# A change to a kernel

A Trainium2 kernel in raw Bass. Each change is traced through the code before it is run; then its result is given, and at the end why.

## The inputs

From the reference program:

~~~python
D_MODEL = 1024
BATCH = 1
SEQ = 256
DEPTH = 1
D_MIX = D_MODEL
D_CONV = D_MIX // 2
CONV_GROUPS = 8
D_GLA = D_MIX - D_CONV
GLA_HEADS = 4
HEAD_V = D_GLA // GLA_HEADS
HEAD_K = HEAD_V // 2
D_GLA_K = GLA_HEADS * HEAD_K
GATE_RANK = 16
GATE_NORMALIZER = 16.0
CHUNK = 64
D_FF = 2816
CONV_WIDTH = 3
EPS = 1e-6
SPLIT_SIZES = (D_CONV, D_CONV, D_CONV,
               D_GLA_K, D_GLA_K, D_GLA, D_GLA,
               GATE_RANK, GATE_RANK)
D_IN = sum(SPLIT_SIZES)
QBLK = 128
P_DIM = 256
MLA_HEADS = 8
Q_LORA = 256
KV_LORA = 128
NOPE_D = 64
ROPE_D = 32
V_D = 64
ROPE_THETA = 10000.0
ML_HEADS = 4
ML_HD = 128
ML_W = ML_HEADS * ML_HD
CONV_K = 4
MIX_W = MLA_HEADS * V_D + ML_W
IN_W = Q_LORA + KV_LORA + ROPE_D + ML_W + ML_W + ML_HEADS + ML_HEADS
N_GROUPS = 4
EXPERTS_PER_GROUP = 8
N_EXPERTS = N_GROUPS * EXPERTS_PER_GROUP
TOP_K = 2
D_EXPERT = 256
MOE_BLK = 128
_drawn_inputs = setup_inputs
def setup_inputs(seed=0):
    out = dict(first_inputs(seed))
    for name, value in second_inputs(seed + 1).items():
        if name != "x":
            out[name + "_2"] = value
    return out
def setup_inputs(seed=0):
    import zlib
    import numpy as np
    out = dict(_drawn_inputs(seed))
    spreads = {}
    factors = {'gate_bias_fwd': 2.871,
     'gate_bias_bwd': 2.804,
     'q_norm_g_2': 8.0,
     'kv_norm_g_2': 7.984,
     'conv_b_2': 3.882,
     'b_igate_2': 64.0,
     'mh_norm_g_2': 13.791,
     'ml_skip_2': 24.863,
     'b_router_group_2': 64.0,
     'b_router_expert_2': 42.057,
     'norm_ple_g_2': 64.0,
     'norm_ffn_g_2': 6.189}
    for name, (base, spread) in spreads.items():
        noise = np.random.default_rng([zlib.crc32(name.encode()), seed]).standard_normal(out[name].shape)
        drawn = base * np.exp(spread * noise) if base else spread * noise
        out[name] = jnp.asarray(drawn.astype(out[name].dtype))
    for name, factor in factors.items():
        out[name] = (out[name] * factor).astype(out[name].dtype)
    return out
~~~

## The kernel

This version passes the check below. Parts that the changes do not touch are left out, as marked.

~~~python
from contextlib import ExitStack
import numpy as np
import concourse.bass as bass
from concourse import mybir
F32 = mybir.dt.float32
F32R = mybir.dt.float32r
BF16 = mybir.dt.bfloat16
I32 = mybir.dt.int32
ALU = mybir.AluOpType
ACT = mybir.ActivationFunctionType
AX = mybir.AxisListType.X
P = 128
SEQ = 256
TB = SEQ // P
D = 1024
KD = D // P
# ... lines 17 to 23 left out
NT = D_FF // P
NPAIR = NT // 2
# ... lines 26 to 34 left out
N_EXP, N_GRP, EPG, F_EXP = 32, 4, 8, 256
COLS = 4
# ... lines 37 to 39 left out
UPC, DNC = 4, 2
CPG = UPC + DNC
NCHUNK = NGRP8 * CPG
UNIT = 4096
# ... lines 44 to 49 left out
        ("conv_b_2", 4), ("mh_norm_g_2", 4), ("ml_skip_2", 4), ("norm_ffn_g_2", 8), ("norm_ple_g_2", 8))
def build(nc, a, out):
    with ExitStack() as ctx:
        sems = {}
# ... lines 54 to 60 stand in the diff
            "pe_route": (("oT_done", 2), ("hmT_done", 2), ("pT_done", 1), ("y2_done", 2), ("logits_done", 2), ("rank_done", 1),
# ... lines 62 to 68 stand in the diff
                         ("skip_ready", 4), ("e_ready", 6), ("pT_ready", 1)),
            "dve_mix1": (("z_ready", 2), ("rest_half", 1), ("cum_ready", 1), ("qk_ready", 6), ("PT_ready", 4),
                         ("m_ready", 2), ("conv_a", 9), ("ya_ready", 1), ("oms_ready", 1), ("on_ready", 2),
# ... lines 72 to 84 left out
        def at(name, n):
            return n + shared[name][1] if name in shared else n
        def sig(name):
            name = shared[name][0] if name in shared else name
            if name not in sems:
                sems[name] = ctx.enter_context(nc.semaphore(name))
            return sems[name]
        def sb(name, shape, dt=F32):
            return ctx.enter_context(nc.sbuf_tensor(name, shape, dt))
        ps = ctx.enter_context(nc.psum_tensor("ps", [P, 8, 512], F32))
        x_tok = sb("x_tok", [P, TB, D])
        hh_at = -(-nc.sbuf_base // 32) * 32
# ... lines 97 to 103 left out
        junk = sb("junk", [P, D])
        gbc_at = -(-nc.sbuf_base // 32) * 32
        gbc = sb("gbc", [P, D])
        ident = sb("ident", [P, P])
        ones = sb("ones", [P, P])
        zb_at = -(-nc.sbuf_base // 32) * 32
        zb = sb("zb", [P, 512], BF16)
# ... lines 111 to 118 left out
        arena_at = -(-nc.sbuf_base // 32) * 32
        NAR = 19072 - (arena_at // 4 + 19072) % 8
# ... lines 121 to 124 left out
        def rounded(name, base, word, n):
            return nc.alloc_sbuf_tensor_at(name, [P, n], F32R, offset=base + 4 * word).ap()
# ... lines 127 to 137 left out
        def v3(t, a_):
            return t.rearrange("p (a b) -> p a b", a=a_)
# ... lines 140 to 157 left out
        Q_IN = off[0]
# ... lines 159 to 168 left out
        gup = take(256)
        rmask = take(512)
        kot = cum.rearrange("p d t -> p (d t)").rearrange("p (b d j c) -> p b d j c", b=2, d=2, j=2)
# ... lines 172 to 178 stand in the diff
        wr = v3(take(288), KD)
        brt = take(36)
        bif = take(8)
# ... lines 182 to 195 left out
        frow3 = hh[0:44, TB * D:TB * D + 3 * P].rearrange("r (t c) -> r t c", t=3)
        FRONT = NAR - 4 * UNIT
# ... lines 198 to 203 left out
        KEEP = off[0]
        assert (arena_at // 4 + KEEP) % 8 == 0
        w_up_parts = rounded("w_up_parts", arena_at, KEEP, 8192).rearrange("p (c part k n) -> p c part k n", c=4, part=2, k=KD)
        w_up_hl = [w_up_parts[:, :, part] for part in range(2)]
        uact_hl = [v4(t, 2, 2) for t in split_pair("uact", arena_at, KEEP + 8192, 1024)]
        hT_hl = [v3(t, KD) for t in split_pair("hT", W_at, 0, 2048)]
        w_dn_hl = [v3(t, 2) for t in split_pair("w_down", W_at, UNIT, 2048)]
        last_dn = [[t[:, 2 * i].rearrange("p k n -> p (k n)") for i in range(2)] for t in w_up_hl]
# ... lines 212 to 323 left out
        RAW = (2, 3, 0, 5)
        HIGH = (1, 4)
        PANEL_DONE = (("k_done", 1), ("v_done", 2), ("gc_done", 2), ("gv_done", 2), ("gb_done", 2), ("go_done", 2), ("y_done", 2))
        dense_low = [rounded(f"dense_low{s}", W_at, s * UNIT, UNIT) for s in RAW]
# ... lines 328 to 354 left out
        def panel_hl(n):
            return [t.rearrange("p (k n) -> p k n", k=KD) for t in (dense_high[n % 2], dense_low[n % 4])]
# ... lines 357 to 580 left out
        def _(act):
# ... lines 582 to 587 left out
            def norm(r, halves=range(TB)):
                for b in halves:
                    if r == 0:
                        act.wait_ge(sig(f"x{b}_landed"), 16)
                    else:
                        act.wait_ge(sig("x_ready"), 2 * (r - 1) + b + 1)
                    link(act.activation(junk[:], x_tok[:, b, :], ACT.Square, scale=D ** -0.5,
# ... lines 595 to 599 left out
            def hand_over(r, b):
                n = 2 * r + b
                for h in range(2):
                    if h == 0:
                        act.wait_ge(sig("y_done"), n + 1)
                    else:
                        act.wait_ge(sig("yg_ready"), 2 * n + 1)
                    act.activation(junk[:, 512 * h:512 * h + 512], ps[:, 4 + 2 * b + h, :], ACT.Square, scale=D ** -0.5,
                                   accum_out=stat[:, 60 + h:61 + h]).then_inc(sig("ysq_ready"), 1)
# ... lines 609 to 616 stand in the diff
                    act.activation(junk[:, 512 * h:512 * h + 512], x_tok[:, b, 512 * h:512 * h + 512], ACT.Square, scale=D ** -0.5,
                                   accum_out=stat[:, 62 + h:63 + h]).then_inc(sig("xhsq_ready"), 1)
                act.wait_ge(sig("xms_ready"), n + 1)
                act.activation(stat[:, c + 2:c + 3], stat[:, c:c + 1], ACT.Sqrt).then_inc(sig("std_ready"), 1)
                act.wait_ge(sig("rstd_ready"), n + 1)
                act.mul(hn[:, b, 512:D], x_tok[:, b, 512:D], stat[:, c + 2:c + 3]).then_inc(sig("hn_half"), 1)
            def round_h(j):
                b, h = divmod(j, 2)
                act.wait_ge(sig("hT_ready"), 4 + j + 1)
                o = (slice(None), slice(4 * h, 4 * h + 4), slice(b * P, b * P + P))
                act.copy(hT_hl[0][o], hT[o]).then_inc(sig("hT_high"), 1)
# ... lines 628 to 630 left out
            for j in range(4):
                b, h = divmod(j, 2)
                act.wait_ge(sig("hT_ready"), j + 1)
                o = (slice(None), slice(4 * h, 4 * h + 4), slice(b * P, b * P + P))
                act.copy(h1[0][o], hT[o]).then_inc(sig("h1_high"), 1)
            def round_panel(n, chunks=range(4)):
# ... lines 637 to 639 left out
                for c in chunks:
                    act.copy(piece(panel_hl(n)[0], n, c), piece(panel(n), n, c)).then_inc(sig("dense_high"), 1)
            round_panel(0)
            act.wait_ge(sig("lr_done"), at("lr_done", 1))
            act.copy(lr[0:48], ps[0:48, 2, 0:SEQ]).then_inc(sig("lr_ready"), 1)
# ... lines 645 to 652 left out
            act.copy(kT, ps[:, 6, :]).then_inc(sig("k_ready"), 1)
            round_panel(2)
            for b in range(TB):
                act.wait_ge(sig("v_done"), at("v_done", b + 1))
                act.copy(v_tok[:, b, :], ps[:, (7, 2)[b], :]).then_inc(sig("v_ready"), 1)
# ... lines 658 to 664 left out
            for h in range(2):
                act.wait_ge(sig("gc_done"), at("gc_done", h + 1))
                act.copy(gcT[:, 2 * h:2 * h + 2, :], ps[:, 3 + h, :]).then_inc(sig("gc_ready"), 1)
            round_panel(4)
            for b in range(TB):
                act.wait_ge(sig("kot_done"), at("kot_done", b + 1))
                act.copy(kot[:, b], ps[:, b, :]).then_inc(sig("kot_ready"), 1)
            round_panel(5)
            for h in range(2):
                act.wait_ge(sig("gb_done"), at("gb_done", h + 1))
                act.copy(gbT[:, 2 * h:2 * h + 2, :], ps[:, 2 + h, :]).then_inc(sig("gb_ready"), 1)
            round_panel(6, (0, 1))
            act.wait_ge(sig("o_done"), at("o_done", 2))
            act.activation(osq, ps[:, 6:8, :], ACT.Square).then_inc(sig("osq_ready"), 1)
            act.wait_ge(sig("ya_ready"), at("ya_ready", 1))
            act.copy(y1[0][:, 0:4, :], yT[:, 0:4, :]).then_inc(sig("y1_high"), 1)
            act.wait_ge(sig("oms_ready"), at("oms_ready", 1))
            act.activation(stat[:, 28:36], stat[:, 20:28], ACT.Sqrt, scale=1.0 / P, bias=epsc[:]).then_inc(sig("ostd_ready"), 1)
            round_panel(6, (2, 3))
            for h in range(2):
                act.wait_ge(sig("go_done"), at("go_done", h + 1))
                act.activation(sgo[:, 2 * h:2 * h + 2, :], ps[:, 4 + h, :], ACT.Silu).then_inc(sig("sgo_ready"), 1)
            act.activation(small[:, 45:46], epsc[:], ACT.Sqrt).then_inc(sig("table_ready"), 1)
            act.dma_start(gbc[:], a["norm_mix_post"][0:1, :].broadcast_to([P, D])).then_inc(sig("gbc_landed"), 16)
            round_panel(7, (0, 1))
            for b in range(TB):
                act.wait_ge(sig("yb_ready"), at("yb_ready", b + 1))
                o = (slice(None), slice(4, 8), slice(b * P, b * P + P))
                act.copy(y1[0][o], yT[o]).then_inc(sig("y1_high"), 1)
            round_panel(7, (2, 3))
            def split_up(p, q, h, chunks=range(4)):
                act.wait_ge(sig(f"up_landed{q}"), h * 32 + 32)
                for c in chunks:
                    i, g = divmod(c, 2)
# ... lines 699 to 710 stand in the diff
                act.wait_ge(sig("up_used"), p * 4 + 4)
                act.wait_ge(sig("cw_ready"), p + 1)
                if not (isinstance(p, int) and p == 0):
                    act.wait_ge(sig("uact_ready"), p)
                for g, c in ((0, cgt[q]), (1, cvt[q])):
                    for i in range(2):
                        w = cwp[q][:, 6 * g + 3 * i + 1:6 * g + 3 * i + 2]
                        act.activation(c[:, i, :], ps[:, 2 * q + i, 256 * g:256 * g + 256], ACT.Copy,
                                       scale=w).then_inc(sig("centre_done"), 1)
                act.wait_ge(sig(f"down_landed{q}"), h * 16 + 16)
                for i in range(2):
                    if not (isinstance(p, int) and p == 0):
                        act.wait_ge(sig("down_used"), p * 2 + i)
                    act.copy(w_dn_hl[0][:, i], DN[q][:, i]).then_inc(sig("down_high"), 1)
                act.wait_ge(sig("tap_done"), p * 8 + 9)
# ... lines 726 to 734 stand in the diff
            conv_mlp(NPAIR - 2, 1, NPAIR // 2 - 1)
            p = NPAIR - 1
# ... lines 737 to 749 stand in the diff
                act.copy(uact_hl[0][:, 0, i], uact[0][:, i]).then_inc(sig("uact_high"), 1)
            act.activation(small[:, 46:47], epsc[:], ACT.Sqrt).then_inc(sig("table_ready"), 1)
            for b in range(TB):
                hand_over(1, b)
            for j in range(4):
                b, h = divmod(j, 2)
                act.wait_ge(sig("hT_ready"), 8 + j + 1)
                o = (slice(None), slice(4 * h, 4 * h + 4), slice(b * P, b * P + P))
                act.copy(h1[0][o], hT[o]).then_inc(sig("hT_high"), 1)
            act.wait_ge(sig("xm_landed"), 16)
            for c in range(4):
                act.copy(proj_high[:, c], PAN[0][:, :, c * P:c * P + P]).then_inc(sig("dense_high"), 1)
            def round_out(parts):
                for h, q in parts:
# ... lines 764 to 766 left out
                    act.copy(wo_part(h, q), PAN[4 + h][:, 2 * q:2 * q + 2, :]).then_inc(sig("dense_high"), 1)
# ... lines 768 to 780 left out
            for h in range(2):
                act.wait_ge(sig("xm_done"), at("xm_done", h + 1))
                for c in (2 * h, 2 * h + 1):
                    act.copy(proj_high[:, c], PAN[1][:, :, c * P:c * P + P]).then_inc(sig("dense_high"), 1)
                act.copy(xmT[:, 2 * h:2 * h + 2, 3:259], v3(ps[:, 6 + h, :], 2)).then_inc(sig("xm_ready"), 1)
# ... lines 786 to 797 left out
            for hp in range(4):
                act.wait_ge(sig("ka_done"), at("ka_done", hp + 1))
                act.copy(kTa[0:64, 2 * hp:2 * hp + 2, :], v3(ps[0:64, 4 + hp, :], 2)).then_inc(sig("kn_ready"), 1)
            for b in range(TB):
                act.wait_ge(sig("v2_done"), at("v2_done", b + 1))
                act.copy(v2[:, b, :, 0:VD], v3(ps[:, b, :], A_HEADS)).then_inc(sig("v2_ready"), 1)
            round_out(WO_PARTS[5:6])
            for h in range(2):
                act.wait_ge(sig("mq_done"), at("mq_done", h + 1))
                act.copy(mqT[:, 2 * h:2 * h + 2, :], v3(ps[:, 2 + h, :], 2)).then_inc(sig("mq_ready"), 1)
# ... lines 808 to 816 left out
            for b in range(TB):
                act.wait_ge(sig("mv_done"), at("mv_done", b + 1))
                act.copy(vext[:, b, :, 0:128], v3(ps[:, 4 + b, :], 4)).then_inc(sig("mv_ready"), 1)
            act.wait_ge(sig("nt_done"), at("nt_done", 1))
            act.wait_ge(sig("sel_built"), 5)
            for r in (0, 64):
                act.copy(nm[r:r + A_HEADS], ps[r:r + A_HEADS, 7, 0:256]).then_inc(sig("nm_high"), 1)
# ... lines 824 to 829 left out
            for b in range(TB):
                act.wait_ge(sig("oT_done"), at("oT_done", b + 1))
                act.copy(h1[0][:, 0:4, b * P:(b + 1) * P], v3(ps[:, b, :], 4)).then_inc(sig("y1_high"), 1)
# ... lines 833 to 835 left out
            for b in range(TB):
                act.wait_ge(sig("ym_ready"), at("ym_ready", b + 1))
                act.copy(h1[0][:, 4:8, b * P:(b + 1) * P], hT[:, 4:8, b * P:(b + 1) * P]).then_inc(sig("y1_high"), 1)
            act.wait_ge(sig("pT_done"), at("pT_done", 1))
            act.copy(pT, v3(ps[:, 0, :], 2)).then_inc(sig("pT_ready"), 1)
# ... lines 841 to 850 left out
            for name in ("sg_ready", "ypa_ready", "ypb_ready", "aT_ready"):
                act.sem_inc(sig(name), 1)
            def act_step(n):
# ... lines 854 to 856 left out
                act.copy(aT, v3(ps[:, 3, 0:256], 2)).then_inc(sig("aT_ready"), 1)
                act.wait_ge(sig("downw_used"), n * DNC + 2 * DNC)
                act.copy(Yp[:, 1, :], ps[:, 2, :]).then_inc(sig("ypb_ready"), 1)
                act.copy(Yp[:, 0, :], ps[:, 3, :]).then_inc(sig("ypa_ready"), 1)
# ... lines 861 to 867 left out
            def last_weight():
                act.wait_ge(sig("moe_done"), 2)
                act.dma_start(gbc[:], a["final_norm_g_2"].rearrange("(a n) -> a n", a=1).broadcast_to([P, D])).then_inc(sig("gbc_landed"), 16)
            def round_gate(pieces):
                for n in pieces:
# ... lines 873 to 875 left out
                    act.copy(wpg_high[h][:, 2 * q:2 * q + 2, :], wpg[h][:, 2 * q:2 * q + 2, :]).then_inc(sig("dense_high"), 1)
            def round_hp(js):
                for j in js:
                    b, h = divmod(j, 2)
                    o = (slice(None), slice(4 * h, 4 * h + 4), slice(b * P, b * P + P))
                    act.wait_ge(sig("hT_ready"), 4 * 4 + j + 1)
                    act.copy(hpT[0][o], hT[o]).then_inc(sig("y1_high"), 1)
# ... lines 883 to 893 left out
            def squares_ple(b):
                act.wait_ge(sig("x_ready"), 2 * 3 + b + 1)
# ... lines 896 to 902 left out
            for b in range(TB):
                act.wait_ge(sig("moe_done"), b + 1)
                act.copy(x_tok[:, b, 512:D], ps[:, 5 + 2 * b, :]).then_inc(sig("xs_ready"), 1)
# ... lines 906 to 926 left out
        def _(dve):
# ... lines 928 to 940 left out
            for j in range(4):
                b, h = divmod(j, 2)
                dve.wait_ge(sig("hT_done"), j + 1)
                dve.tensor_tensor(hT[:, 4 * h:4 * h + 4, b * P:(b + 1) * P], ps[:, j, :].rearrange("p (k t) -> p k t", k=4),
                                  par_c("norm_mix_pre", 4 * h, 4).unsqueeze(2).broadcast_to([P, 4, P]),
                                  ALU.mult).then_inc(sig("hT_ready"), 1)
# ... lines 947 to 951 left out
            def turn_out(r, gain, j):
                b, h = divmod(j, 2)
                bank = (j, j + 2 * b)[r == 2]
                dve.wait_ge(sig("hT_done"), 4 * r + j + 1)
                dve.tensor_tensor(hT[:, 4 * h:4 * h + 4, b * P:(b + 1) * P], v3(ps[:, bank, :], 4),
                                  par_c(gain, 4 * h, 4).unsqueeze(2).broadcast_to([P, 4, P]), ALU.mult).then_inc(sig("hT_ready"), 1)
            def hand_over(r, gain):
                dve.wait_ge(sig("gbc_landed"), 16 * (r + 1))
                for b in range(TB):
                    n = 2 * r + b
                    dve.wait_ge(sig("y_done"), n + 1)
                    for h in (1, 0):
                        if h == 0:
                            dve.wait_ge(sig("ysq_ready"), 2 * n + 1)
                        dve.tensor_tensor(hn[:, b, 512 * h:512 * h + 512], ps[:, 4 + 2 * b + h, :], gbc[:, 512 * h:512 * h + 512],
                                          ALU.mult).then_inc(sig("yg_ready"), 1)
# ... lines 968 to 974 stand in the diff
                    dve.wait_ge(sig("ystd_ready"), n + 1)
                    link(dve.reciprocal(ry, ry))
                    dve.wait_ge(sig("yg_ready"), 2 * n + 2)
# ... lines 978 to 980 left out
                    dve.wait_ge(sig("xh_ready"), 2 * n + 2)
                    dve.sem_inc(sig("x_ready"), 1)
                    c = 4 * (r + 1) + b
# ... lines 984 to 998 stand in the diff
                dve.wait_ge(sig("hT_high"), j + 1)
                dve.tensor_tensor(hT_hl[1][o], hT[o], hT_hl[0][o].bitcast(F32), ALU.subtract).then_inc(sig("hT_low"), 1)
            for j in range(4):
                b, h = divmod(j, 2)
# ... lines 1003 to 1005 left out
            def remainder(n, chunks=range(4)):
                for c in chunks:
                    dve.wait_ge(sig("dense_high"), 4 * n + c + 1)
                    dve.tensor_tensor(piece(panel_hl(n)[1], n, c), piece(panel(n), n, c),
                                      piece(panel_hl(n)[0], n, c).bitcast(F32), ALU.subtract).then_inc(sig("dense_low"), 1)
            remainder(0)
            remainder(1)
            for d, name in enumerate(("gate_bias_fwd", "gate_bias_bwd")):
                dve.wait_ge(sig("pre_done"), at("pre_done", d + 1))
                dve.tensor_tensor(v3(zz[:, d, :], 2), v3(ps[:, 4 + d, :], 2),
                                  par_c(name, 0, 2).unsqueeze(2).broadcast_to([P, 2, SEQ]), ALU.add).then_inc(sig("z_ready"), 1)
# ... lines 1017 to 1031 left out
            dve.sem_inc(sig("rest_ready"), 1)
# ... lines 1033 to 1057 left out
            for k in range(3):
# ... lines 1059 to 1070 left out
                dve.sem_inc(sig("S_ready"), 1)
# ... lines 1072 to 1088 left out
            dve.wait_ge(sig("osq_ready"), at("osq_ready", 1))
            dve.tensor_reduce(stat[:, 20:28], v3(osq.rearrange("p a t -> p (a t)"), 8), AX, ALU.add).then_inc(sig("oms_ready"), 1)
            dve.wait_ge(sig("y1_high"), 1)
            dve.tensor_tensor(y1[1][:, 0:4, :], yT[:, 0:4, :], y1[0][:, 0:4, :].bitcast(F32), ALU.subtract).then_inc(sig("y1_low"), 1)
            dve.wait_ge(sig("ostd_ready"), at("ostd_ready", 1))
            link(dve.reciprocal(stat[:, 28:36], stat[:, 28:36]))
            for b in range(TB):
                dve.tensor_tensor(on[:, b, :].rearrange("p (j h c) -> p h j c", j=2, h=2), o_ps(b),
                                  v4(stat[:, 28:36], 2, 2)[:, :, b, :].unsqueeze(3).broadcast_to([P, 2, 2, P]),
                                  ALU.mult).then_inc(sig("on_ready"), 1)
            remainder(6, (2, 3))
            dve.wait_ge(sig("sgo_ready"), at("sgo_ready", 2))
            for b in range(TB):
                dve.wait_ge(sig("onT_done"), at("onT_done", b + 1))
# ... lines 1103 to 1105 left out
            for b in range(TB):
                o = (slice(None), slice(4, 8), slice(b * P, b * P + P))
                dve.wait_ge(sig("y1_high"), b + 2)
                dve.tensor_tensor(y1[1][o], yT[o], y1[0][o].bitcast(F32), ALU.subtract).then_inc(sig("y1_low"), 1)
            remainder(7, (2, 3))
            def split_up(p, q, chunks=range(4)):
                for c in chunks:
                    i, g = divmod(c, 2)
# ... lines 1114 to 1123 stand in the diff
                if not (isinstance(p, int) and p == 0):
                    dve.wait_ge(sig("tap_done"), p * 8 + 1)
                dve.tensor_copy(cwp[q], cw[:, bass.ds(p * 12, 12)]).then_inc(sig("cw_ready"), 1)
                dve.wait_ge(sig("centre_done"), p * 4 + 4)
                dve.wait_ge(sig("cw_ready"), p + 1)
                for side in range(2):
                    for g, c in ((0, cgt[q]), (1, cvt[q])):
                        for i in range(2):
                            w = cwp[q][:, 6 * g + 3 * i + 2 * side:6 * g + 3 * i + 2 * side + 1]
                            u = ps[:, 2 * q + i, 256 * g:256 * g + 256]
                            if side == 0:
                                o, s = c[:, i, 1:256], u[:, 0:255]
                            else:
                                o, s = c[:, i, 0:255], u[:, 1:256]
                            dve.scalar_tensor_tensor(o, s, w, o, ALU.mult, ALU.add).then_inc(sig("tap_done"), 1)
                    dve.wait_ge(sig("tap_done"), p * 8 + 5 + 4 * side)
                for i in range(2):
                    dve.wait_ge(sig("down_high"), p * 2 + i + 1)
                    dve.tensor_tensor(w_dn_hl[1][:, i], DN[q][:, i], w_dn_hl[0][:, i].bitcast(F32),
                                      ALU.subtract).then_inc(sig("down_low"), 1)
                dve.wait_ge(sig("gact_ready"), p + 1)
                dve.tensor_tensor(uact[q], gact[q], cvt[q], ALU.mult).then_inc(sig("uact_ready"), 1)
                dve.wait_ge(sig("uact_ready"), p + 2)
                dve.wait_ge(sig("uact_high"), p + 1)
                dve.tensor_tensor(uact_hl[1][:, q], uact[q], uact_hl[0][:, q].bitcast(F32), ALU.subtract)\
                   .then_inc(sig("uact_low"), 1)
# ... lines 1150 to 1156 stand in the diff
                conv_mlp(i * 2 + 2, 0, i + 1)
            conv_mlp(NPAIR - 2, 1, NPAIR // 2 - 1)
            p = NPAIR - 1
# ... lines 1160 to 1168 stand in the diff
                        w = cwp[0][:, 6 * g + 3 * i + 2 * side:6 * g + 3 * i + 2 * side + 1]
                        u = ps[:, i, 256 * g:256 * g + 256]
                        if side == 0:
                            o, s = c[:, i, 1:256], u[:, 0:255]
                        else:
# ... lines 1174 to 1179 stand in the diff
                dve.wait_ge(sig("uact_high"), p + 1 + i)
                dve.tensor_tensor(uact_hl[1][:, 0, i], uact[0][:, i], uact_hl[0][:, 0, i].bitcast(F32), ALU.subtract)\
                   .then_inc(sig("uact_low"), 1)
            hand_over(1, "norm_mix_g_2")
            for j in range(4):
                b, h = divmod(j, 2)
                o = (slice(None), slice(4 * h, 4 * h + 4), slice(b * P, b * P + P))
                dve.wait_ge(sig("hT_high"), 4 + j + 1)
                dve.tensor_tensor(h1[1][o], hT[o], h1[0][o].bitcast(F32), ALU.subtract).then_inc(sig("hT_low"), 1)
            def lower_xm(c):
                o = (slice(None), slice(None), slice(c * P, c * P + P))
                dve.wait_ge(sig("dense_high"), 32 + c + 1)
                dve.tensor_tensor(xm_low[o], PAN[0][o], proj_high[:, c].bitcast(F32), ALU.subtract).then_inc(sig("dense_low"), 1)
# ... lines 1193 to 1200 left out
            each = quarter.unsqueeze(1).broadcast_to([P, TB, 2, ROPE // 2])
            link(dve.tensor_copy(ptk, pos.bitcast(I32)))
            link(dve.tensor_tensor(ang, ptk.unsqueeze(2).unsqueeze(3).broadcast_to([P, TB, 2, ROPE // 2]),
                                   invf.unsqueeze(1).unsqueeze(1).broadcast_to([P, TB, 2, ROPE // 2]), ALU.mult))
# ... lines 1205 to 1210 left out
            dve.sem_inc(sig("ang_ready"), 1)
# ... lines 1212 to 1232 left out
            for n, op in ((0, ALU.subtract), (1, ALU.add)):
                dve.tensor_tensor(krt.rearrange("p b (d n c) -> p b d n c", d=2, n=2)[:, :, :, n, :],
                                  kro[0][:, :, n:n + 1, :].broadcast_to([P] + half),
                                  kro[1][:, :, n:n + 1, :].broadcast_to([P] + half), op).then_inc(sig("gk_ready"), 1)
# ... lines 1237 to 1284 left out
            dve.sem_inc(sig("warg_all"), 1)
# ... lines 1286 to 1334 left out
                dve.tensor_tensor(h1[1][o], src, h1[0][o].bitcast(F32), ALU.subtract).then_inc(sig("y1_low"), 1)
# ... lines 1336 to 1502 left out
                    dve.tensor_tensor(hpT[1][o], hT[o], hpT[0][o].bitcast(F32), ALU.subtract).then_inc(sig("y1_low"), 1)
# ... lines 1504 to 1511 left out
                dve.tensor_copy(x_tok[:, b, 0:512], ps[:, 4 + 2 * b, :]).then_inc(sig("x_ready"), 1)
# ... lines 1513 to 1541 left out
        def _(pe):
            def keep_busy(bank, n):
                for _ in range(n):
                    pe.matmul(ps[:, bank, :], zb[:, 0:P], zb[:], start=True, stop=True, skip_group_check=True)
# ... lines 1546 to 1555 left out
            def turn_h(r, b):
                for h in range(2):
                    j = 2 * b + h
                    bank = (j, j + 2 * b)[r == 2]
                    if h == 0:
                        pe.wait_ge(sig("hn_ready"), 2 * r + b + 1)
                    else:
                        pe.wait_ge(sig("hn_half"), 2 * (r - 1) + b + 1)
                    for k in range(4):
                        last = pe.transpose(ps[:, bank, k * P:(k + 1) * P], hn[:, b, (4 * h + k) * P:(4 * h + k + 1) * P], ident[:])
                    last.then_inc(sig("hT_done"), 1)
            def product(o, lhs, rhs, first, last_k):
                pe.matmul(o, lhs[0], rhs[0], start=first, stop=False, skip_group_check=True)
                pe.matmul(o, lhs[0], rhs[1], start=False, stop=False, skip_group_check=True)
                return pe.matmul(o, lhs[1], rhs[0], start=False, stop=last_k, skip_group_check=True)
            def project_T(n, tile, bank, signal):
                for i in range(2):
                    pe.wait_ge(sig("dense_low"), 4 * n + tile + i + 1)
# ... lines 1574 to 1584 left out
            pe.wait_ge(sig("hT_ready"), 4)
# ... lines 1586 to 1600 left out
            for b in range(TB):
                for k in range(KD):
                    pe.wait_ge(sig("dense_low"), 4 + k // 2 + 1)
# ... lines 1604 to 1648 left out
            for b in range(TB):
                for h in range(HEADS):
                    j, hh = divmod(h, 2)
                    o = 256 * b + P * j
                    pe.matmul(ps[:, 6 + hh, o:o + P], PT[:, b, h, :], v_tok[:, b, h * P:(h + 1) * P],
                              start=(j == 0), stop=False, skip_group_check=True)
                for c in (2 * b, 2 * b + 1):
                    r = 64 * (c % 2)
                    for d in range(2):
# ... lines 1658 to 1660 left out
                        for h in range(HEADS):
                            j, hh = divmod(h, 2)
                            o = 256 * b + P * j
                            last = pe.matmul(ps[r:r + 64, 6 + hh, o:o + P],
                                             q_in[64 * hh:64 * hh + 64, d, 256 * j + c * CH:256 * j + (c + 1) * CH],
                                             S_st[64 * hh:64 * hh + 64, 3 * d + k, j, :],
                                             start=False, stop=True, skip_group_check=True)
                last.then_inc(sig("o_done"), 1)
            project(5, "go", (4, 5), (("m_ready", 2), ("m_ready", 2)))
            for b in range(TB):
                pe.wait_ge(sig("on_ready"), at("on_ready", b + 1))
                for h in range(HEADS):
                    last = pe.transpose(ps[:, b, h * P:(h + 1) * P], on[:, b, h * P:(h + 1) * P], ident[:])
# ... lines 1674 to 1713 stand in the diff
                pe.wait_ge(sig("uact_low"), p + 1)
                for i in range(2):
                    pe.wait_ge(sig("down_low"), p * 2 + i + 1)
                    for b in range(TB):
                        for half in range(2):
                            last = product(ps[:, 4 + 2 * b + half, :], [t[:, q, i, b * P:(b + 1) * P] for t in uact_hl],
# ... lines 1720 to 1747 stand in the diff
            pe.wait_ge(sig("c_done"), at("c_done", 2))
            pe.sem_inc(sig("a2_used"), 1)
            def tiles(low, banks, ready, base, signal):
                for h in range(2):
                    for i in range(2):
                        c = 2 * h + i
                        pe.wait_ge(sig(ready), base + c + 1)
                        for k in range(KD):
                            last = product(ps[:, banks[h], 256 * i:256 * i + 256], [proj_high[:, c, k, :], low[:, k, c * P:c * P + P]],
                                           [t[:, k, :] for t in h1], k == 0, k == KD - 1)
                    last.then_inc(sig(signal), 1)
            pe.wait_ge(sig("hT_low"), 8)
            tiles(xm_low, (6, 7), "dense_low", 32, "xm_done")
            pe.wait_ge(sig("cn_ready"), at("cn_ready", 4))
            for b in range(TB):
                for k in range(3):
                    last = pe.transpose(ps[:, b, k * P:(k + 1) * P], cn[:, b, k * P:(k + 1) * P], ident[:])
                last.then_inc(sig("cT_done"), 1)
            pe.wait_ge(sig("gk_ready"), at("gk_ready", 4))
            for b in range(TB):
                for n, t in ((0, krt), (1, trig)):
                    pe.matmul(ps[64:128, 4, 256 * n + b * P:256 * n + (b + 1) * P], t[:, b, :], ident[:], start=True, stop=True)
# ... lines 1770 to 1776 left out
            pe.sem_inc(sig("zw_used"), 1)
# ... lines 1778 to 1814 left out
            pe.sem_inc(sig("uq_used"), 1)
# ... lines 1816 to 1862 left out
            def turned_scores(n):
# ... lines 1864 to 1870 left out
                for hh in range(heads):
                    pe.matmul(o[:, hh, :], v3(selr, A_HEADS)[0:72, h + hh, :], nm[0:72, kb * P:SEQ], start=(hh == 0), stop=False,
                              skip_group_check=True)
                pe.matmul(o[:, :, 0:CH], mrow[0:1, 0:P], mrow[0:1, P:P + CH * heads], start=False, stop=False, skip_group_check=True)
                for hh in range(heads):
                    last = pe.matmul(o[:, hh, :], kTa[:, h + hh, kb * P:(kb + 1) * P], qTa[:, h + hh, kb * P:SEQ], start=False, stop=True,
                                     skip_group_check=True)
                last.then_inc(sig("st_done"), 1)
            def attend(n):
# ... lines 1880 to 1884 left out
                for kb in range(b + 1):
                    for hh in range(4):
                        h = 4 * hq + hh
                        e = EB[:, h, :] if kb else EA[:, h, b * P:(b + 1) * P]
                        last = pe.matmul(o[:, hh, :], e, v2[:, kb, h, :], start=(kb == 0 and hh == 0), stop=(kb == b),
                                         skip_group_check=True)
# ... lines 1891 to 1980 left out
            def set_sum(b, half):
                if half == 0:
                    pe.wait_ge(sig("x_ready"), 4 + b + 1)
                return pe.matmul(ps[:, 4 + 2 * b + half, :], ident[:], x_tok[:, b, 512 * half:512 * half + 512], start=True, stop=False,
                                 skip_group_check=True)
# ... lines 1986 to 2135 left out
def kernel(**inputs):
# ... lines 2137 to 2144 left out
    up = _np.concatenate([_np.asarray(inputs[name])[0] for name in ("w_gate_e_2", "w_up_e_2")], axis=2)
    up = up.reshape(NGRP8, COLS, UPC, 2, P, 2 * F_EXP).transpose(0, 2, 4, 1, 3, 5).reshape(NGRP8, UPC, P, UNIT)
    down = _np.asarray(inputs["w_down_e_2"])[0].reshape(NGRP8, COLS, DNC, P, D).transpose(0, 2, 3, 1, 4).reshape(NGRP8, DNC, P, UNIT)
# ... lines 2148 to 2164 left out
~~~

## The check

Each version is built for the chip and then run in the instruction-level simulator with its race detector on. The run must end, and the outputs must be finite and agree with the reference within bounds. A version can fail by a data race, a semaphore race, a deadlock, NaN or inf, wrong values, a read of memory that it has not written, or a refusal by the build. The simulator fills memory that was never written with NaN and refuses most reads of bytes that still belong to an earlier tile. The race detector takes semaphore waits and drains, with what follows from them, as order. Queue order serves between TensorE's matmuls and transposes, except in the row-tile case below; on another engine it does not order a compute instruction's write after an earlier compute instruction's read, whatever the distance. It also counts as data races, when nothing orders them, two engines on one PSUM bank and 32-partition quadrant, reads included; two matmuls from different row tiles of one tiling mode into one bank and quadrant; and two Pool instructions in which different Q7 cores both read or both write the same 16 partitions, the cores being counted from each operand's start partition. A wait on an engine's compute instruction covers its earlier compute instructions. Most reads of SBUF or PSUM bytes last written under another tensor's name are refused, padding included.

## Change 1, to the kernel above

~~~diff
--- before.py
+++ after.py
@@ -54,7 +54,7 @@
         STEPS = {
             "pe_mix1": (("lr_done", 1), ("q_done", 1), ("pre_done", 2), ("k_done", 1), ("v_done", 2), ("gc_done", 2),
                         ("scores_done", 4), ("kot_done", 2), ("gv_done", 2), ("kv_done", 3), ("gb_done", 2),
-                        ("o_done", 2), ("go_done", 2), ("onT_done", 2)),
+                        ("o_done", 2), ("go_done", 2), ("onT_done", 2), ("u_done", 3), ("u_turned", 1)),
             "pe_mix2": (("c_done", 2), ("xm_done", 2), ("cT_done", 2), ("turned_done", 1), ("z2_done", 2),
                         ("gT_done", 1), ("negM_done", 2), ("qa_done", 4), ("ka_done", 4), ("v2_done", 2),
                         ("mq_done", 2), ("sa_done", 6), ("mk_done", 2), ("mv_done", 2), ("nt_done", 1)),
@@ -62,7 +62,7 @@
                          ("pw_done", 4)),
             "act_mix1": (("lr_ready", 1), ("q_ready", 1), ("ln_ready", 1), ("k_ready", 1), ("v_ready", 2),
                          ("exp_ready", 4), ("gc_ready", 2), ("kot_ready", 2), ("gb_ready", 2),
-                         ("osq_ready", 1), ("ostd_ready", 1), ("sgo_ready", 2)),
+                         ("osq_ready", 1), ("ostd_ready", 1), ("sgo_ready", 2), ("uc_ready", 3)),
             "act_mix2": (("cs_ready", 1), ("cstd_ready", 1), ("gln_ready", 1), ("xm_ready", 2), ("sz_ready", 2),
                          ("xc_ready", 4), ("qn_ready", 4), ("kn_ready", 4), ("v2_ready", 2), ("mq_ready", 2),
                          ("floor_ready", 1), ("wexp_ready", 4), ("mk_ready", 2), ("mv_ready", 2), ("nm_high", 2),
@@ -172,7 +172,7 @@
         PT = la.rearrange("p d t -> p (d t)").rearrange("p (b h i) -> p b h i", b=2, h=4)
         osq = E2
         h1 = [v3(rounded("h1_high", junk_at, 0, 2 * D), KD), v3(rounded("h1_low", hh_at, 0, 2 * D), KD)]
-        y1 = [v3(rounded("y1_high", arena_at, Q_IN, 2 * D), KD), v3(rounded("y1_low", hh_at, 2 * D, 2 * D), KD)]
+        y1 = [v3(rounded("y1_high", arena_at, NAR - UNIT, 2 * D), KD), v3(rounded("y1_low", hh_at, 2 * D, 2 * D), KD)]
         off[0] = 0
         iot = take(SEQ + CAP)
         ustrict = take(P)
@@ -609,8 +609,6 @@
                 act.wait_ge(sig("yms_ready"), n + 1)
                 act.activation(stat[:, 42 + 4 * r + b:43 + 4 * r + b], stat[:, 40 + 4 * r + b:41 + 4 * r + b], ACT.Sqrt)\
                    .then_inc(sig("ystd_ready"), 1)
-                if b == 1 and r == 0:
-                    round_h(0)
                 c = 4 * (r + 1) + b
                 for h in range(2):
                     act.wait_ge(sig("xh_ready"), 2 * n + h + 1)
@@ -699,12 +697,25 @@
                     if not (isinstance(p, int) and p == 0):
                         act.wait_ge(sig("up_used"), p * 4 + c - 3)
                     act.copy(w_up_hl[0][:, c], U[q][:, :, g, i * P:(i + 1) * P]).then_inc(sig("up_high"), 1)
-            split_up(0, 0, 0, (0, 1))
+            split_up(0, 0, 0)
             for b in range(TB):
                 hand_over(0, b)
-            act.dma_start(gbc[:], a["norm_ffn_post"][0:1, :].broadcast_to([P, D])).then_inc(sig("gbc_landed"), 16)
-            for j in range(1, 4):
-                round_h(j)
+                if b == 1:
+                    act.dma_start(gbc[:], a["norm_ffn_post"][0:1, :].broadcast_to([P, D])).then_inc(sig("gbc_landed"), 16)
+                else:
+                    round_h(0)
+                    round_h(1)
+            def copy_up(n, b, c0, c1):
+                act.wait_ge(sig("u_done"), at("u_done", n))
+                act.copy(junk[:, 512 * b + c0 * P:512 * b + c1 * P], ps[:, 4 + b, c0 * P:c1 * P]).then_inc(sig("uc_ready"), 1)
+            copy_up(1, 0, 0, 4)
+            round_h(2)
+            round_h(3)
+            copy_up(2, 1, 0, 2)
+            split_up(1, 1, 0, (0, 1))
+            copy_up(3, 1, 2, 4)
+            split_up(1, 1, 0, (2, 3))
+            act.wait_ge(sig("u_turned"), at("u_turned", 1))
             def conv_mlp(p, q, h, more=True):
                 if more:
                     split_up(p + 1, 1 - q, h + q)
@@ -726,9 +737,7 @@
                 act.activation(gact[q], cgt[q], ACT.Silu).then_inc(sig("gact_ready"), 1)
                 act.wait_ge(sig("uact_ready"), p + 2)
                 act.copy(uact_hl[0][:, q], uact[q]).then_inc(sig("uact_high"), 1)
-            act.wait_ge(sig("x_ready"), 2)
-            split_up(0, 0, 0, (2, 3))
-            conv_mlp(0, 0, 0)
+            conv_mlp(0, 0, 0, False)
             with act.Fori(0, NPAIR // 2 - 1) as i:
                 conv_mlp(i * 2 + 1, 1, i)
                 conv_mlp(i * 2 + 2, 0, i + 1)
@@ -737,13 +746,17 @@
             act.wait_ge(sig("cw_ready"), p + 1)
             act.wait_ge(sig("uact_ready"), p)
             act.wait_ge(sig("down_landed0"), (NPAIR // 2) * 16 + 16)
-            for i in range(2):
+            def last_down(i):
                 act.wait_ge(sig("up_used"), p * 4 + 2 * i + 1)
                 act.copy(last_dn[0][i], DN[0][:, i]).then_inc(sig("down_high"), 1)
+            last_down(0)
+            for i in range(2):
                 act.wait_ge(sig("up_used"), p * 4 + 2 * i + 2)
                 for g, c in ((0, cgt[0]), (1, cvt[0])):
                     w = cwp[0][:, 6 * g + 3 * i + 1:6 * g + 3 * i + 2]
                     act.activation(c[:, i, :], ps[:, i, 256 * g:256 * g + 256], ACT.Copy, scale=w).then_inc(sig("centre_done"), 1)
+                if i == 0:
+                    last_down(1)
                 act.wait_ge(sig("tap_done"), p * 8 + 5 + 4 * i)
                 act.activation(gact[0][:, i], cgt[0][:, i], ACT.Silu).then_inc(sig("gact_ready"), 1)
                 act.wait_ge(sig("uact_ready"), p + 2 + i)
@@ -968,7 +981,7 @@
                     dve.wait_ge(sig("ysq_ready"), 2 * n + 2)
                     dve.scalar_tensor_tensor(stat[:, 40 + 4 * r + b:41 + 4 * r + b], stat[:, 60:61], EPS, stat[:, 61:62], ALU.add,
                                              ALU.add).then_inc(sig("yms_ready"), 1)
-                    if b == 1:
+                    if b == 1 and r == 1:
                         turn_out(r + 1, gain, 0)
                         turn_out(r + 1, gain, 1)
                     ry = stat[:, 42 + 4 * r + b:43 + 4 * r + b]
@@ -984,15 +997,19 @@
                     dve.wait_ge(sig("xhsq_ready"), 2 * n + 2)
                     dve.scalar_tensor_tensor(stat[:, c:c + 1], stat[:, 62:63], EPS, stat[:, 63:64], ALU.add,
                                              ALU.add).then_inc(sig("xms_ready"), 1)
-                    if b == 1 and r == 0:
-                        lower_h(0)
                     dve.wait_ge(sig("std_ready"), 2 * (r + 1) + b + 1)
                     dve.reciprocal(stat[:, c + 2:c + 3], stat[:, c + 2:c + 3]).then_inc(sig("rstd_ready"), 1)
                     dve.wait_ge(sig("rstd_ready"), n + 1)
                     dve.tensor_scalar(hn[:, b, 0:512], x_tok[:, b, 0:512], stat[:, c + 2:c + 3], None,
                                       ALU.mult).then_inc(sig("hn_ready"), 1)
-                turn_out(r + 1, gain, 2)
-                turn_out(r + 1, gain, 3)
+                    if r == 0:
+                        for j in (2 * b, 2 * b + 1):
+                            turn_out(r + 1, gain, j)
+                        for j in (2 * b, 2 * b + 1):
+                            lower_h(j)
+                if r == 1:
+                    turn_out(r + 1, gain, 2)
+                    turn_out(r + 1, gain, 3)
             def lower_h(j):
                 b, h = divmod(j, 2)
                 o = (slice(None), slice(4 * h, 4 * h + 4), slice(b * P, b * P + P))
@@ -1114,10 +1131,8 @@
                     dve.wait_ge(sig("up_high"), p * 4 + c + 1)
                     dve.tensor_tensor(w_up_hl[1][:, c], U[q][:, :, g, i * P:(i + 1) * P],
                                       w_up_hl[0][:, c].bitcast(F32), ALU.subtract).then_inc(sig("up_low"), 1)
-            split_up(0, 0, (0, 1))
+            split_up(0, 0)
             hand_over(0, "norm_ffn_pre")
-            for j in range(1, 4):
-                lower_h(j)
             def conv_mlp(p, q, h, more=True):
                 if more:
                     split_up(p + 1, 1 - q)
@@ -1150,7 +1165,6 @@
             dve.wait_ge(sig("params_out"), 3)
             dve.sem_inc(sig("tap_done"), 1)
             dve.sem_inc(sig("uact_ready"), 1)
-            split_up(0, 0, (2, 3))
             conv_mlp(0, 0, 0)
             with dve.Fori(0, NPAIR // 2 - 1) as i:
                 conv_mlp(i * 2 + 1, 1, i)
@@ -1160,9 +1174,11 @@
             dve.wait_ge(sig("tap_done"), p * 8 + 1)
             dve.tensor_copy(cwp[0], cw[:, p * 12:p * 12 + 12]).then_inc(sig("cw_ready"), 1)
             dve.wait_ge(sig("cw_ready"), p + 1)
-            for i in range(2):
+            def last_down(i):
                 dve.wait_ge(sig("down_high"), p * 2 + i + 1)
                 dve.tensor_tensor(last_dn[1][i], DN[0][:, i], last_dn[0][i].bitcast(F32), ALU.subtract).then_inc(sig("down_low"), 1)
+            last_down(0)
+            for i in range(2):
                 dve.wait_ge(sig("centre_done"), p * 4 + 2 * i + 2)
                 for side in range(2):
                     for g, c in ((0, cgt[0]), (1, cvt[0])):
@@ -1174,6 +1190,8 @@
                             o, s = c[:, i, 0:255], u[:, 1:256]
                         dve.scalar_tensor_tensor(o, s, w, o, ALU.mult, ALU.add).then_inc(sig("tap_done"), 1)
                     dve.wait_ge(sig("tap_done"), p * 8 + 1 + 4 * i + 2 * side + 2)
+                if i == 0:
+                    last_down(1)
                 dve.wait_ge(sig("gact_ready"), p + 1 + i)
                 dve.tensor_tensor(uact[0][:, i], gact[0][:, i], cvt[0][:, i], ALU.mult).then_inc(sig("uact_ready"), 1)
                 dve.wait_ge(sig("uact_ready"), p + 2 + i)
@@ -1674,40 +1692,64 @@
                 last.then_inc(sig("onT_done"), 1)
             pe.wait_ge(sig("y1_low"), 1)
             pe.wait_ge(sig("sgo_ready"), at("sgo_ready", 2))
-            for half in range(2):
-                for b in range(TB):
-                    for k in range(4):
-                        pe.wait_ge(sig("dense_low"), 4 * (6 + half) + k // 2 + 1)
-                        product(ps[:, 4 + 2 * b + half, :], [t[:, k, b * P:(b + 1) * P] for t in y1],
-                                [t[:, k, :] for t in panel_hl(6 + half)], k == 0, False)
-            for b in range(TB):
-                pe.wait_ge(sig("y1_low"), b + 2)
-                for half in range(2):
-                    for k in range(4, KD):
-                        pe.wait_ge(sig("dense_low"), 4 * (6 + half) + k // 2 + 1)
-                        last = product(ps[:, 4 + 2 * b + half, :], [t[:, k, b * P:(b + 1) * P] for t in y1],
-                                       [t[:, k, :] for t in panel_hl(6 + half)], False, k == KD - 1)
-                last.then_inc(sig("y_done"), 1)
+            def out_rows(b, half, ks):
+                for k in ks:
+                    pe.wait_ge(sig("dense_low"), 4 * (6 + half) + k // 2 + 1)
+                    last = product(ps[:, 4 + 2 * b + half, :], [t[:, k, b * P:(b + 1) * P] for t in y1],
+                                   [t[:, k, :] for t in panel_hl(6 + half)], k == 0, k == KD - 1)
+                return last
+            out_rows(0, 0, range(4))
+            out_rows(1, 0, range(4))
+            out_rows(0, 1, range(4))
+            pe.wait_ge(sig("y1_low"), 2)
+            out_rows(0, 0, range(4, KD))
+            out_rows(0, 1, range(4, KD)).then_inc(sig("y_done"), 1)
+            out_rows(1, 1, range(4))
+            pe.wait_ge(sig("y1_low"), 3)
+            out_rows(1, 0, range(4, KD))
             turn_h(1, 0)
-            keep_busy(3, 8)
-            for k in range(24):
-                pe.matmul(ps[:, 3, 0:P], y1[0][:, k % KD, 0:P], y1[0][:, k % KD, 0:P], start=True, stop=True, skip_group_check=True)
+            out_rows(1, 1, range(4, KD)).then_inc(sig("y_done"), 1)
+            u_tok = v3(junk[:], TB)
+            def up_tokens(b, c0, c1):
+                pe.wait_ge(sig("up_low"), c1)
+                for k in range(KD):
+                    if k % 4 == 0:
+                        pe.wait_ge(sig("hT_low"), 2 * b + k // 4 + 1)
+                    last = product(ps[:, 4 + b, c0 * P:c1 * P], [t[:, k, b * P:(b + 1) * P] for t in hT_hl],
+                                   [t[:, c0:c1, k, :] for t in w_up_hl], k == 0, k == KD - 1)
+                return last
+            def turn_up(b, c0, c1):
+                for c in range(c0, c1):
+                    i, g = divmod(c, 2)
+                    last = pe.transpose(ps[:, i, 256 * g + b * P:256 * g + (b + 1) * P], u_tok[:, b, c * P:(c + 1) * P], ident[:])
+                return last
+            up_tokens(0, 0, 4).then_inc(sig("u_done"), 1)
             turn_h(1, 1)
-            pe.wait_ge(sig("hT_ready"), 4 + 2)
-            keep_busy(0, 8)
             pe.wait_ge(sig("x_ready"), 2)
-            for n in range(4):
-                pe.matmul(ps[:, 4 + n, :], zb[:, 0:P], zb[:], start=True, stop=False, skip_group_check=True)
-            def up(p, q):
-                if not (isinstance(p, int) and p == 0):
-                    pe.wait_ge(sig("tap_done"), p * 8 - 7)
+            for n in range(2):
+                pe.matmul(ps[:, 6 + n, :], zb[:, 0:P], zb[:], start=True, stop=False, skip_group_check=True)
+            pe.wait_ge(sig("uc_ready"), at("uc_ready", 1))
+            pe.matmul(ps[:, 4, :], zb[:, 0:P], zb[:], start=True, stop=False, skip_group_check=True)
+            turn_up(0, 0, 4)
+            for h in range(2):
+                last = up_tokens(1, 2 * h, 2 * h + 2)
+                last.then_inc(sig("u_done"), 1)
+                pe.sem_inc(sig("up_used"), 2)
+            def last_turns():
+                pe.wait_ge(sig("uc_ready"), at("uc_ready", 2))
+                turn_up(1, 0, 2)
+                pe.wait_ge(sig("uc_ready"), at("uc_ready", 3))
+                turn_up(1, 2, 4).then_inc(sig("u_turned"), 1)
+                pe.matmul(ps[:, 5, :], zb[:, 0:P], zb[:], start=True, stop=False, skip_group_check=True)
+            def up(p, q, behind_first=None):
+                pe.wait_ge(sig("tap_done"), p * 8 - 7)
                 for c in range(4):
+                    if c == 1 and behind_first:
+                        behind_first()
                     pe.wait_ge(sig("up_low"), p * 4 + c + 1)
                     i, g = divmod(c, 2)
                     o = ps[:, 2 * q + i, 256 * g:256 * g + 256]
                     for k in range(KD):
-                        if isinstance(p, int) and p == 0 and c == 0 and k % 4 == 0:
-                            pe.wait_ge(sig("hT_low"), 3 + k // 4)
                         last = product(o, [t[:, c, k, :] for t in w_up_hl], [t[:, k, :] for t in hT_hl], k == 0, k == KD - 1)
                     last.then_inc(sig("up_used"), 1)
             def down(p, q):
@@ -1720,28 +1762,52 @@
                                            [t[:, i, 512 * half:512 * half + 512] for t in w_dn_hl], False, True)
                     last.then_inc(sig("down_used"), 1)
             pe.sem_inc(sig("down_used"), 1)
-            up(0, 0)
-            with pe.Fori(0, NPAIR // 2) as i:
+            up(1, 1, last_turns)
+            down(0, 0)
+            up(2, 0)
+            down(1, 1)
+            with pe.Fori(1, NPAIR // 2 - 1) as i:
                 up(i * 2 + 1, 1)
                 down(i * 2, 0)
                 up(i * 2 + 2, 0)
                 down(i * 2 + 1, 1)
-            for b in range(TB):
-                for i in range(2):
-                    pe.wait_ge(sig("uact_low"), NPAIR + i)
-                    pe.wait_ge(sig("down_low"), 2 * (NPAIR - 1) + i + 1)
-                    for half in range(2):
-                        last = product(ps[:, 4 + 2 * b + half, :], [t[:, 0, i, b * P:(b + 1) * P] for t in uact_hl],
-                                       [t[i][:, 512 * half:512 * half + 512] for t in last_dn], False, True)
-                last.then_inc(sig("y_done"), 1)
+            up(NPAIR - 2, 1)
+            down(NPAIR - 3, 0)
+            up(NPAIR - 1, 0)
+            def down_before(b, i, halves):
+                pe.wait_ge(sig("uact_low"), NPAIR - 1)
+                pe.wait_ge(sig("down_low"), 2 * (NPAIR - 2) + i + 1)
+                for half in halves:
+                    product(ps[:, 4 + 2 * b + half, :], [t[:, 1, i, b * P:(b + 1) * P] for t in uact_hl],
+                            [t[:, i, 512 * half:512 * half + 512] for t in w_dn_hl], False, True)
+            def down_last(b, i):
+                pe.wait_ge(sig("uact_low"), NPAIR + i)
+                pe.wait_ge(sig("down_low"), 2 * (NPAIR - 1) + i + 1)
+                for half in range(2):
+                    last = product(ps[:, 4 + 2 * b + half, :], [t[:, 0, i, b * P:(b + 1) * P] for t in uact_hl],
+                                   [t[i][:, 512 * half:512 * half + 512] for t in last_dn], False, True)
+                return last
+            down_before(0, 0, range(2))
+            down_before(0, 1, range(2))
+            down_last(0, 0)
+            down_before(1, 0, range(2))
+            down_before(1, 1, range(1))
+            down_last(0, 1).then_inc(sig("y_done"), 1)
+            down_before(1, 1, range(1, 2))
+            down_last(1, 0)
+            down_last(1, 1).then_inc(sig("y_done"), 1)
             pe.wait_ge(sig("y_done"), 4)
             pe.sem_inc(sig("mlp_done"), 2)
             pe.wait_ge(sig("a2_landed"), 16)
-            keep_busy(0, 16)
-            for b in range(TB):
-                turn_h(2, b)
-                pe.wait_ge(sig("hT_ready"), 4 * 2 + 2 * b + 2)
+            keep_busy(0, 4)
+            turn_h(2, 0)
+            keep_busy(3, 6)
+            for b in range(TB):
                 for k in range(KD):
+                    if k % 4 == 0:
+                        pe.wait_ge(sig("hT_ready"), 4 * 2 + 2 * b + k // 4 + 1)
+                    if b == 0 and k == 6:
+                        turn_h(2, 1)
                     last = pe.matmul(ps[:, 2 + b, 0:424], hT[:, k, b * P:(b + 1) * P], wA[:, k, :],
                                      start=(k == 0), stop=(k == KD - 1))
                 last.then_inc(sig("c_done"), 1)
~~~

### Trace

1. The diff, in order.
 - STEPS: `u_done` 3 and `u_turned` 1 join `pe_mix1`; `uc_ready` 3 joins `act_mix1`.
 - `y1_high` moves to arena word `NAR - UNIT`.
 - Scalar: `round_h(0)` leaves `hand_over`. `split_up(0,0,0)` takes all four chunks early. `round_h(0)`, `round_h(1)` follow `hand_over(0, 0)`. New `copy_up` reads banks 4 and 5 into `junk`. Pair 1 is split early, then a wait on `u_turned`. `last_down` is interleaved.
 - Vector: `turn_out` and `lower_h` run per `b` in round 0; the split of pair 0 and the last down split are reordered.
 - Tensor: `out_rows` order changes. `up_tokens` writes bank `4 + b`, and `turn_up` transposes `junk` into banks 0 and 1. Bank zeroing, the loop bounds, `down_before`/`down_last` and the warm-up change.

2. Do the shared counts hold? On `pe_mix1` the old total is 1+1+2+1+2+2+4+2+2+3+2+2+2+2 = 28. `u_done` therefore reaches 29, 30, 31 and `u_turned` 32. Tensor issues them in that order after `onT_done`. On `act_mix1`, `uc_ready` comes after `sgo_ready`, and the scalar queue issues it last. The counts agree.

3. Is the new `y1_high` legal? `NAR` makes `arena_at // 4 + NAR` a multiple of 8 and `UNIT` is 4096, so alignment holds. The writers are the same `act.copy(y1[0]...)` lines, under the same name, before `y1_low`. Some of the other occupants of words near 14976 and of `w_up_parts` chunks 2 and 3 are on left-out lines. No fault can be read from the printed ones.

4. Can `round_h(0)` overwrite `dense_low` of panel 6, which starts at word 0 of `W_at` like `hT_hl`? It waits `hT_ready` 5, which needs `hT_done` 5 from `turn_h(1, 0)`. That call follows `out_rows(1, 0, range(4, KD))`, the last reader of panel 6. Matmuls complete in order, so the overwrite is ordered. The `out_rows(1, 1, range(4, KD))` still to come reads panel 7, in slots 4 and 5.

5. Can `turn_out(1, gain, 0)` harm `y1_low` if `hT` shares its bytes? The remaining `out_rows(1, 1, ...)` reads token columns 128:256 while `turn_out` 0 and 1 write columns 0:128. With the same `[KD, SEQ]` layout these are disjoint. Where `hT` lies is left out.

6. Does the first new product meet old readers of bank 4? `up_tokens(0, 0, 4)` waits `hT_low` 1, which follows Vector's complete `b = 0` body and the scalar `hT_high` 1, issued after `hand_over(0, 0)`. Both engines' reads of banks 4 and 5 have ended. `up_low` 4 comes from Vector's `split_up(0, 0)` ahead of `hand_over`. No cycle arises: Vector's `b = 1` needs `y_done` 2, issued before `up_tokens`.

7. Shapes: moving operand `t[:, 0:4, k, :]` is 4 x 128 = 512 columns, one bank, and stationary `t[:, k, b*P:(b+1)*P]` is 128 wide. The output is tokens by features. `turn_up` puts chunk c = 2i+g at `ps[:, i, 256*g + b*P ...]`, the layout of the old `up(0, 0)`. `u_tok` is a view of `junk`, written as `junk`, so the name matches.

8. Token block 1, run by hand, both trips of `for h in range(2)`.
 h = 0: `up_tokens(1, 0, 2)` waits `up_low` 2 and `hT_low` 3 and 4, writes `ps[:, 5, 0:256]`, then `u_done` goes to 2.
 `pe.sem_inc(sig("up_used"), 2)` does not wait for anything.
 h = 1: `up_tokens(1, 2, 4)` waits `up_low` 4 and `hT_low` 3 and 4, all already met, and writes `ps[:, 5, 256:512]`, 24 matmuls.

9. Meanwhile the scalar queue, having issued `round_h(3)`, runs `copy_up(2, 1, 0, 2)`. It waits only for `u_done` 2 and reads `ps[:, 5, 0:256]`. Is that read ordered against the h = 1 writes to bank 5? The scalar side would have to wait `u_done` 3, which it does only in the later `copy_up(3, 1, 2, 4)`. The tensor side would have to wait `uc_ready` 2, which stands only in `last_turns`, after both trips. Neither direction has an edge. Columns differ, yet bank 5 and all four quadrants are shared. The Trainium skill's PSUM page says a TensorE write and a ScalarE read on one bank and quadrant collide even at disjoint columns, and that guarding goes by bank. This is a bank conflict on every schedule.

10. Does block 0 do the same? `copy_up(1, 0, 0, 4)` reads bank 4 after `u_done` 1, and the zeroing of bank 4 waits `uc_ready` 1. That one is ordered. Zeroing bank 5 waits `uc_ready` 3, also ordered.

11. Is the bare `sem_inc` of `up_used` dangerous for `w_up_hl`? It may fire before the matmuls end. However, scalar's `split_up(1, 1, 0, (0, 1))` stands behind `u_done` 2 and `(2, 3)` behind `u_done` 3, and Vector's part follows `up_high`. The chunk readers are finished.

12. `junk` after the transposes: its next writer is `hand_over(1, ...)`, behind the wait on `u_turned`. Pair 0's taps in banks 0 and 1 stand behind the same wait.

13. Loops: `NPAIR` is 11, so `Fori(1, 4)` gives ups 3 to 8 and downs 2 to 7. After it come up 9, down 8, up 10. `down_used` reaches 1 + 18 = 19, what scalar's pair 9 needs (18 and 19). `down_before` handles pair 9 with q = 1, then pair 10 uses `last_dn`. Each output bank gets both pairs before its `y_done`.

14. Tail: `turn_h(2, 1)` inside the `b = 0` product writes banks 6 and 7; its products are in bank 2. The turned values of `b = 0` are awaited by halves, and no deadlock appears.

15. Weighing: step 9 is certain and depends on no hidden line. Hidden placements in steps 3 and 5 are only possible faults. The forecast is a race report on bank 5, between the second half of `up_tokens(1, ...)` and `copy_up(2, 1, 0, 2)`.

Verdict before the run: it fails with a data race (chance of passing: 5 in 100).

### Result

The version failed with a data race.

~~~text
PsumBankConflict: PSUM bank conflict (core 0): Activation READ(ps) and the earlier PE WRITE(ps) both use PSUM bank 5, partitions 0-31, and nothing orders them: the earlier instruction is PE instruction #848 and engine Activation is only synchronized with PE instructions through #829.
Prior Instruction I-4241 :  PE Matmult out=[dt.float32@ps_set+2816:[[4096, 128], [1, 256]]] in=[dt.float32r@w_up_parts_53_set+4864:[[8192, 128], [2048, 2], [1, 128]], dt.float32r@hT_high_56_set+1664:[[2048, 128], [1, 128]]] start_tensor_calc=False stop_tensor_calc=False tile_size=(128, 128) tile_position=(0, 0) 
Current Instruction I-828 : ACT TensorCopy wait:S[pe_mix1]>=30 out=[dt.float32@junk_set+512:[[1024, 128], [1, 256]]] in=[dt.float32@ps_set+2560:[[4096, 128], [1, 256]]]  update:S[act_mix1]++1
~~~

## Trying a fix

Step 9 found this. `copy_up(2, 1, 0, 2)` is I-828: it waits `pe_mix1` 30 and reads bank 5 from word 2560. I-4241 belongs to `up_tokens(1, 2, 4)`, writing from word 2816. That wait must count `u_done` 3, which is 31.

~~~diff
--- before.py
+++ after.py
@@ -712,5 +712,5 @@
             round_h(2)
             round_h(3)
-            copy_up(2, 1, 0, 2)
+            copy_up(3, 1, 0, 2)
             split_up(1, 1, 0, (0, 1))
             copy_up(3, 1, 2, 4)
~~~

Both copies out of bank 5 now follow the last `up_tokens` matmul, and the next write to that bank waits `uc_ready` 3. Both `uc_ready` increments keep their places. No cycle arises: `u_done` 3 needs `up_low` 4 and `hT_low` 4, whose scalar parts are issued earlier. The early splits stay behind finished readers. The risk left is a second fault in the moved `y1_high`, the left-out lines or the reordered tail, hidden so far by the early stop. Chance of passing: 80 in 100.

The patched version passed the check.

The pass confirms that the missing order on bank 5 was the fault, and that the moved `y1_high` and reordered tail raise none in the check; the patched version was not run on a chip. The patch cures the fault. It gives up the overlap of the first `copy_up` from bank 5, and of the split of pair 1 behind it, with the second half of `up_tokens`.

## Why change 1 failed

The deciding rule is in the check: two engines on one PSUM bank and quadrant need an order, whatever the columns.

Before the change `up(0, 0)` wrote banks 0 and 1 directly, so no scalar copy stood between parts of a product. Banks 4 to 7 were zeroed only after `x_ready` 2.

A chip would be exposed too: the skill's PSUM page measured such a pair as a collision error with wrong reads, if the two overlap in time.

The trace in hindsight. The forecast before the run was right; step 9 decided it.

In step 9, "This is a bank conflict on every schedule" holds for the check, which asks for an order; a collision on the chip also needs the two accesses to overlap in time.

Step 14 is false in "writes banks 6 and 7": `turn_h(2, 1)` has j = 2 and 3 and takes `j + 2 * b`, so banks 4 and 5.

The counts of steps 2 and 13 hold on recount: 28 steps before `u_done`, and `down_used` 19. So do the 24 matmuls of step 8.

Steps 3 and 5 left placements open because the lines are left out. The patched version keeps those placements, and its pass settles them for the check only.

To carry over. When a tensor product is split into parts with a signal after each, so that another engine copies one part while the next is computed, check that the next part lies in a different PSUM bank or in other 32-partition quadrants, or that the two are ordered: either the next part waits for the copy, or, as in the patch, the copy waits for the last part. Separate columns of one bank do not suffice.
